# A change to a kernel

A Trainium2 kernel in raw Bass. Each change is traced through the code before it is run; then its result is given, and at the end why.

## The inputs

From the reference program:

~~~python
D_MODEL = 1024
BATCH = 1
SEQ = 256
DEPTH = 2
DEC_BATCH = 1
DEC_SEQ = 64
PAST_LEN = 256
CHUNK = 64
Q_BLOCK = 128
EPS = 1e-6
NEG_INF = -1e30
H_A = 4
DK_A = 32
DV_A = 64
GLA_RANK = 16
GLA_TAU = 16.0
H_D = 4
DK_D = 64
DV_D = 128
H_R = 4
DK_R = 64
DV_R = 64
ROPE_BASE = 10000.0
D_FF = 2816
W_GLA = H_A * DV_A
W_DIFF = H_D * DV_D
W_RET = H_R * DV_R
D_MIX = W_GLA + W_DIFF + W_RET
IN_SPLITS = (GLA_RANK, H_A * DK_A, H_A * DK_A, W_GLA, W_GLA,
             2 * H_D * DK_D, 2 * H_D * DK_D, W_DIFF,
             H_R * DK_R, H_R * DK_R, W_RET, W_RET)
D_IN = 3344
kernel_name = 'hymba_gla_diff_retention_macaron_step'
_drawn_inputs = setup_inputs
def setup_inputs(seed: int = 0) -> dict:
    key = jax.random.key(seed)
    ks = jax.random.split(key, 24)
    f32 = jnp.float32
    def nrm(k, shape, scale):
        return jax.random.normal(k, shape, f32) * scale
    def gain(k, shape):
        return 1.0 + 0.05 * jax.random.normal(k, shape, f32)
    return {
        'x_prompt': nrm(ks[0], (BATCH, SEQ, D_MODEL), 1.0),
        'x_sample': nrm(ks[1], (DEC_BATCH, DEC_SEQ, D_MODEL), 1.0),
        'cache_diff_k': nrm(ks[2], (DEPTH, DEC_BATCH, PAST_LEN, H_D, 2 * DK_D), 1.0),
        'cache_diff_v': nrm(ks[3], (DEPTH, DEC_BATCH, PAST_LEN, H_D, DV_D), 1.0),
        'state_gla': nrm(ks[4], (DEPTH, DEC_BATCH, H_A, DK_A, DV_A), 1.0),
        'state_ret': nrm(ks[5], (DEPTH, DEC_BATCH, H_R, DK_R, DV_R), 1.0),
        'ffn1_norm_pre': gain(ks[6], (DEPTH, D_MODEL)),
        'ffn1_w_up': nrm(ks[7], (DEPTH, D_MODEL, 2 * D_FF), D_MODEL ** -0.5),
        'ffn1_w_down': nrm(ks[8], (DEPTH, D_FF, D_MODEL), D_FF ** -0.5),
        'ffn1_norm_post': gain(ks[9], (DEPTH, D_MODEL)),
        'mix_norm_pre': gain(ks[10], (DEPTH, D_MODEL)),
        'w_in': nrm(ks[11], (DEPTH, D_MODEL, D_IN), D_MODEL ** -0.5),
        'w_gla_a2': nrm(ks[12], (DEPTH, GLA_RANK, H_A * DK_A), GLA_RANK ** -0.5),
        'b_gla_a': nrm(ks[13], (DEPTH, H_A * DK_A), 0.1),
        'gla_norm': gain(ks[14], (DEPTH, H_A, DV_A)),
        'diff_lambda': nrm(ks[15], (DEPTH, 4, DK_D), 0.1),
        'diff_subln': gain(ks[16], (DEPTH, DV_D)),
        'ret_norm': gain(ks[17], (DEPTH, H_R, DV_R)),
        'w_out': nrm(ks[18], (DEPTH, D_MIX, D_MODEL), D_MIX ** -0.5),
        'mix_norm_post': gain(ks[19], (DEPTH, D_MODEL)),
        'ffn2_norm_pre': gain(ks[20], (DEPTH, D_MODEL)),
        'ffn2_w_up': nrm(ks[21], (DEPTH, D_MODEL, 2 * D_FF), D_MODEL ** -0.5),
        'ffn2_w_down': nrm(ks[22], (DEPTH, D_FF, D_MODEL), D_FF ** -0.5),
        'ffn2_norm_post': gain(ks[23], (DEPTH, D_MODEL)),
    }
def setup_inputs(seed=0):
    import zlib
    import numpy as np
    out = dict(_drawn_inputs(seed))
    spreads = {}
    factors = {'diff_lambda': 3.473}
    for name, (base, spread) in spreads.items():
        noise = np.random.default_rng([zlib.crc32(name.encode()), seed]).standard_normal(out[name].shape)
        drawn = base * np.exp(spread * noise) if base else spread * noise
        out[name] = jnp.asarray(drawn.astype(out[name].dtype))
    for name, factor in factors.items():
        out[name] = (out[name] * factor).astype(out[name].dtype)
    return out
~~~

## The kernel

This version passes the check below. Parts that the changes do not touch are left out, as marked.

~~~python
from contextlib import ExitStack
import numpy as np
import concourse.bass as bass
from concourse import mybir
F32 = mybir.dt.float32
F32R = mybir.dt.float32r
U8 = mybir.dt.uint8
ACT = mybir.ActivationFunctionType
ALU = mybir.AluOpType
AX = mybir.AxisListType
P = 128
DEPTH, D, D_FF, D_IN = 2, 1024, 2816, 3344
T_P, T_S, PAST = 256, 64, 256
T = T_P + T_S
KD = D // P
KF = D_FF // P
TOK = (0, 128, 192)
EPS = 1e-6
RANK, H, DK_A, DV_A, DK_D, DV_D, DK_R, DV_R = 16, 4, 32, 64, 64, 128, 64, 64
C_BIAS, C_GLA, C_ATT, C_RET, C_LAM, C_ATT1, C_MAPS = 0, 1, 3, 4, 6, 7, 8
PARAMS = 6 * KD + 9
ROW_B = 6 * 2 * KD
ROW_GLA, ROW_ATT, ROW_RET = ROW_B + 2, ROW_B + 6, ROW_B + 8
ROWS = ROW_B + 12
THIRD = ((0, 8), (8, 15), (15, 22))
N_UP, N_DOWN, N_MIX, N_OUT = 2 * KF, 3 * KD, 27, KD
U_F1, U_MIX = 0, N_UP + N_DOWN
U_OUT = U_MIX + N_MIX
U_F2 = U_OUT + N_OUT
UNITS = U_F2 + N_UP + N_DOWN
SLOTS = 6
X_IN_BANK = (4, 5, 7)
X_BANK, Y_BANK = (0, 1, 4, 5, 7, 6), (0, 1, 4, 5, 7, 2)
G_F1, G_MIX = 0, KF + KD
G_OUT = G_MIX + N_MIX
G_F2 = G_OUT + N_OUT
GROUPS = G_F2 + KF + KD
GQ, GK, GV, RQ, RK, RV, GR, RG = 0, 1, 2, 4, 6, 8, 22, 24
DQ, DKK, DV = (10, 13, 16, 19), (11, 14, 17, 20), (12, 15, 18, 21)
NZ = 26
W_IN_TILE = (0, 1, 2, 3, 18, 19, 20, 21, 22, 23, 6, 10, 14, 7, 11, 15, 8, 12, 16, 9, 13, 17, 4, 5, 24, 25)
ROW_AT = {0: (0, 2), 1: (2, 2), 6: (4, 2), 7: (6, 2), 2: (8, 1), 3: (9, 1)}
HEAD_ORDER = (2, 3, 4, 5, 0, 1, 6, 7)
STAT_OF = {"b": 4, "c": 5}
STAT_BANK = {"b": 4, "c": 6}
LEVELS = (128, 64, 32, 16, 8, 4, 2, 1, 0)
SPLITS = DKK + DV + (GV, GV + 1, RV, RV + 1)
ATT = [(h, b) for h in range(H) for b in range(3)]
KEYS = (1, 2, 3)
BIAS_AT = (0, 128, 384)
OPENING = 4
PIECES = 8
G_BANK = tuple(v if v < OPENING + 2 else (v - OPENING - 2) % 3 for v in range(N_MIX))
G_PRIOR = tuple(max([w for w in range(v) if G_BANK[w] == G_BANK[v]], default=None) for v in range(N_MIX))
def tile_steps(v, *cuts):
    at = (0,) + cuts + (KD,)
    return [("part", v, a, b) for a, b in zip(at, at[1:])]
P8 = {v: tile_steps(v, 4) for v in range(OPENING, N_MIX)}
SCHEDULE = (
# ... lines 60 to 156 left out
MILESTONES = milestones()
READER = {"tok": ("act", "tok"), "rot": ("dve", "rot"), "ret_kt": ("act", "ret_kt"), "ketok": ("act", "ketok"), "ret_s": ("dve", "ret_s"),
          "ret_state": ("dve", "ret_state"), "ret_o": ("dve", "ret_o"), "ret_mu": ("dve", "ret_xc"), "stat": ("act", "sqrt_")}
SHARED = [(kind, "" if not arg else arg[0]) for kind, *arg in SCHEDULE
          if kind in READER and (kind, *arg) not in (("rot", 0), ("rot", 1), ("stat", "b"), ("stat", "c"))]
ROT_BANK = (6, 7, 3, 3)
def constants():
    parts, at = [], {}
    def add(name, a):
        at[name] = (sum(x.shape[1] for x in parts), a.shape[1])
        parts.append(a.astype(np.float32))
# ... lines 168 to 172 left out
    add("lam", np.tile(np.concatenate([lam, 1.0 - lam])[None, :], (P, 1)))
# ... lines 174 to 198 left out
    def bias(qp, kp):
        return np.where(kp[None, :] // 64 <= qp[:, None] // 64, -np.abs(qp[:, None] - kp[None, :]), -1e30)
# ... lines 201 to 221 left out
def build(nc, ins, outs, table_at):
    ctx = ExitStack()
    with ctx:
        def sb(name, shape, dt=F32):
            return ctx.enter_context(nc.sbuf_tensor(name, shape, dt))
        def sem(name):
            return ctx.enter_context(nc.semaphore(name))
        raw0 = (nc.sbuf_base + 31) // 32 * 32
        raw = [sb(f"raw{s}", [P, KD * P]) for s in range(SLOTS)]
        w_h = [sb(f"w_h{s}", [P, KD * P], F32R) for s in range(SLOTS)]
        w_l = [nc.alloc_sbuf_tensor_at(f"w_l{s}", [P, KD * P], F32R, offset=raw0 + s * 4 * KD * P) for s in range(SLOTS)]
        x = sb("x", [P, KD, T])
        y = sb("y", [P, KD, T])
        NCONST = sum(n for _, n in table_at.values())
        FIRST = table_at["rot"][0]
        N_PAR = 16 * 10
        NCONST -= 8 * P
        const = sb("const", [P, NCONST])
# ... lines 240 to 254 left out
        def placer(start):
            here = [start]
            def place(name, shape, dt=F32):
                size = (1 if dt == U8 else 4) * int(np.prod(shape[1:]))
                t = nc.alloc_sbuf_tensor_at(name, shape, dt, offset=here[0])
                here[0] += (size + 31) // 32 * 32
                return t
            return place, here
# ... lines 263 to 267 left out
        hid_h = place("hid_h", [P, KF, T], F32R)
# ... lines 269 to 315 left out
        ps = ctx.enter_context(nc.psum_tensor("ps", [P, 8, 512], F32))
        ps_g, ps_m = ps[:, 0:4, :], ps[:, 4:8, :]
        ps_stat, ps_rs = ps[:, 6, :], ps[:, 7, :]
        x_out = const[:, table_at["cos"][0]:table_at["cos"][0] + 3 * D].rearrange("p (i c) -> p i c", i=3)
        def half(i, hf):
            return i, slice(hf * 512, hf * 512 + 512)
        def slot(l, u):
            return (l * UNITS + u) % SLOTS
        def C(name):
            a, n = table_at[name]
            return const[:, a:a + n]
# ... lines 327 to 333 left out
        w_hi, w_lo, w_used = sem("w_hi"), sem("w_lo"), sem("w_used")
# ... lines 335 to 337 left out
        xn_hi, xn_lo = sem("xn_hi"), sem("xn_lo")
# ... lines 339 to 363 left out
        def mark(who, instruction, name):
            reached[who] = reached[who] % len(MILESTONES[who]) + 1
            assert place_of[who][name] == reached[who], (who, name, MILESTONES[who][reached[who] - 1])
            instruction.then_inc(mix[who], 1)
        def after(e, l, who, name):
            e.wait_ge(mix[who], l * len(MILESTONES[who]) + place_of[who][name])
        def then_pass(e):
            e.sem_inc(passed, 1)
# ... lines 372 to 374 left out
        def _(sp):
            def load(l, u, s, src, k):
                sp.wait_ge(w_used, l * UNITS + u + 1)
                sp.dma_start(raw[s][:, 0:k * P].rearrange("p (k c) -> p k c", k=k), src).then_inc(raw_in[s], 16)
            def columns(w, l, c, r0=0, r1=D):
                return w[l, r0:r1, c].rearrange("(k p) c -> p k c", p=P)
            def up_pair(l, u0, w_up, q, i):
                for g in range(2):
                    u = 2 * q + g
                    load(l, 6 * i + (u0 + u), slot(l, u0 + u), columns(w_up, l, bass.ds(3 * P * i + (g * D_FF + q * P), P)), KD)
            def ffn(l, u0, w_up, w_down):
                with sp.Fori(0, KF // 3) as i:
                    for q in range(3):
                        up_pair(l, u0, w_up, q, i)
                up_pair(l, u0, w_up, 0, KF // 3)
                with sp.Fori(0, KD // 2) as i:
                    for b in range(2):
                        for t, (a, z_) in enumerate(THIRD):
                            u = u0 + N_UP + 3 * b + t
                            load(l, 6 * i + u, slot(l, u), columns(w_down, l, bass.ds(2 * P * i + b * P, P), a * P, z_ * P), z_ - a)
            sp.dma_start(x_in[:, 0:2, :], ins["x_prompt"][0].rearrange("(i p) c -> p i c", p=P)).then_inc(x_loaded, 16)
            sp.dma_start(x_in[0:64, 2, :], ins["x_prompt"][0, TOK[2]:T_P, :]).then_inc(x_loaded, 16)
            sp.dma_start(x_in[64:128, 2, :], ins["x_sample"][0]).then_inc(x_loaded, 16)
            for l in range(DEPTH):
                ffn(l, U_F1, ins["ffn1_w_up"], ins["ffn1_w_down"])
                for v in range(N_MIX):
                    c = 0 if v == 0 else RANK + W_IN_TILE[v - 1] * P
                    load(l, U_MIX + v, slot(l, U_MIX + v), columns(ins["w_in"], l, slice(c, c + P)), KD)
                for v in range(N_OUT):
                    load(l, U_OUT + v, slot(l, U_OUT + v), columns(ins["w_out"], l, slice(v * P, v * P + P)), KD)
                ffn(l, U_F2, ins["ffn2_w_up"], ins["ffn2_w_down"])
            for hf in range(2):
                r, c = half(0, hf)
                sp.wait_ge(y_rows, 2 * hf + 1)
                sp.dma_start(outs["y_prompt"][0, r * P:(r + 1) * P, c], x_out[:, r, c]).then_inc(y_stored, 16)
            for hf in range(2):
                r, c = half(2, hf)
                sp.wait_ge(y_last, hf + 1)
                sp.dma_start(outs["y_sample"][0, :, c], x_out[64:128, r, c]).then_inc(y_stored, 16)
        def landed(l, u):
            return 16 * ((l * UNITS + u) // SLOTS + 1)
        def blocks_of(u):
            if U_F1 + N_UP <= u < U_MIX or U_F2 + N_UP <= u < UNITS:
                a, z_ = THIRD[(u - (U_F1 if u < U_MIX else U_F2) - N_UP) % 3]
                return z_ - a
            return KD
        def hi(act, l, u, i=0):
            if u >= UNITS:
                l, u = l + 1, u - UNITS
            if l < DEPTH:
                s, cols = slot(l, u), blocks_of(u) * P
                act.wait_ge(raw_in[s], 16 * i + landed(l, u))
                act.activation(w_h[s][:, 0:cols], raw[s][:, 0:cols], ACT.Copy).then_inc(w_hi, 1)
        def lo(dve, l, u, i=0):
            if u >= UNITS:
                l, u = l + 1, u - UNITS
            if l < DEPTH:
                s, cols = slot(l, u), blocks_of(u) * P
                dve.wait_ge(w_hi, 6 * i + (l * UNITS + u + 1))
                dve.tensor_tensor(w_l[s][:, 0:cols], raw[s][:, 0:cols], w_h[s][:, 0:cols], ALU.subtract).then_inc(w_lo, 1)
        @block.gpsimd
        def _(pool):
            def add_y(l, m):
                for k in range(1, KD):
                    pool.wait_ge(y_norm, (l * 3 + m) * KD + k + 1)
                    pool.tensor_tensor(x[:, k, :], x[:, k, :], y[:, k, :], ALU.add).then_inc(x_new, 1)
            def sum_x(l, n):
                for k in range(5, KD):
                    pool.wait_ge(sq_x, (l * 3 + n) * KD + k + 1)
                    if k > 5:
                        pool.wait_ge(x_add, (l * 3 + n) * 2 + k - 5)
                    i = pool.tensor_tensor(ssum_x[:, :], y[:, 4, :] if k == 5 else ssum_x[:, :], y[:, k, :], ALU.add)
                    i.then_inc(x_add if k < KD - 1 else x_sum_hi, 1)
            def dist(l, n):
                c = LEVELS[n]
                cols = slice(0, T_P if c >= 64 else T)
                if n >= 2:
                    after(pool, l, "pool", f"qk{n - 2}")
                else:
                    after(pool, l, "dve", "decay")
                v = decay[:, cols].rearrange("p (b c) -> p b c", c=2 * c)
                mark("pool", pool.tensor_tensor(wgt[n % 2][:, cols].rearrange("p (b c) -> p b c", c=2 * c), v,
                                                v[:, :, c - 1:c].broadcast_to([P, v.shape[1], 2 * c]), ALU.subtract), f"dist{n}")
            def qk(l, n):
                cols = slice(0, T_P if LEVELS[n] >= 64 else T)
                after(pool, l, "act", f"weight{n}")
                if n >= 2:
                    after(pool, l, "pe", f"level{n - 2}")
                w = wgt[n % 2][:, cols].rearrange("p (o t) -> p o t", o=1)
                mark("pool", pool.tensor_tensor(qk_w[n % 2][:, :, cols], z[:, GQ:GQ + 2, cols], w.broadcast_to([P, 2, w.shape[2]]),
                                                ALU.mult), f"qk{n}")
            for v in range(2):
                lo(pool, 0, v)
            for l in range(DEPTH):
                sum_x(l, 0)
                if l == 0:
                    for i in range(PIECES):
                        pool.wait_ge(w_used, SLOTS + 8 + 5 * i)
                        a, b = FIRST + i * (NCONST - FIRST) // PIECES, FIRST + (i + 1) * (NCONST - FIRST) // PIECES
                        pool.dma_start(const[:, a:b], ins["tables"][:, a:b]).then_inc(tables_loaded, 16)
                    pool.dma_start(pick[0:44, :, :].rearrange("p a b -> p (a b)"), ins["tables"][0:44, NCONST:]).then_inc(pick_loaded, 16)
                    pool.wait_ge(w_used, SLOTS + 8 + 5 * PIECES)
                    pool.dma_start(mask[:, :], ins["masks"]).then_inc(masks_loaded, 16)
                pool.wait_ge(w_used, SLOTS + l * UNITS + U_MIX)
                then_pass(pool)
                pool.dma_start(kc_raw, ins["cache_diff_k"][bass.ds(l, 1), 0].rearrange("a (i p) h d -> p (a i) (h d)", p=P)
# ... lines 481 to 522 left out
                        after(pool, l, "dve", "ret_state")
                        then_pass(pool)
                        for i, name in enumerate(("prompt", "sample")):
                            pool.dma_start(outs[f"state_ret_{name}"][bass.ds(l, 1), 0].rearrange("a (j h) d v -> (a h d) j v", j=2),
                                           st_r[:, i, :, :]).then_inc(st_stored, 16)
                add_y(l, 1)
                sum_x(l, 2)
                if l < DEPTH - 1:
                    add_y(l, 2)
            for hf in range(2):
                r, c = half(2, hf)
                pool.wait_ge(y_scaled, hf + 1)
                pool.tensor_tensor(x_out[:, r, c], x_out[:, r, c], x_in[:, r, c], ALU.add).then_inc(y_last, 1)
            pool.wait_ge(kv_stored, DEPTH * 4 * 16)
            pool.wait_ge(st_stored, DEPTH * 4 * 16)
        @block.tensor
        def _(pe):
            pe.sem_inc(w_used, SLOTS)
            def product(out, s, blk, xh, xl, first, last):
                w = slice(blk * P, blk * P + P)
                pe.matmul(out, w_h[s][:, w], xl, start=first, stop=False)
                pe.matmul(out, w_l[s][:, w], xh, start=False, stop=False)
                return pe.matmul(out, w_h[s][:, w], xh, start=False, stop=last)
            def tile_part(s, bank, k0, k1, order=range(KD), xh=xn_h, xl=xn_l):
                for i in range(k0, k1):
                    k = order[i]
                    mm = product(ps[:, bank, 0:T], s, k, xh[:, k, :], xl[:, k, :], i == 0, i == KD - 1)
                if k1 == KD:
                    mm.then_inc(w_used, 1)
            def opening_step(l, u0, n, i, order=range(KD), xh=xn_h, xl=xn_l):
                pe.wait_ge(xn_lo, (l * 4 + n) * KD + i + 1)
                for t in range(OPENING):
                    if i == 0:
                        pe.wait_ge(w_lo, l * UNITS + u0 + t + 1)
                    tile_part(slot(l, u0 + t), t, i, i + 1, order, xh, xl)
            def opening(l, u0, n, m):
                for i in range(KD // 2):
                    opening_step(l, u0, n, i)
                for t in range(OPENING):
                    if t == OPENING - 1:
                        stat_x(l, m)
                    for i in range(KD // 2, KD):
                        if t == 0:
                            pe.wait_ge(xn_lo, (l * 4 + n) * KD + i + 1)
                        tile_part(slot(l, u0 + t), t, i, i + 1)
            def stat_x(l, m):
                pe.wait_ge(x_sum, l * 3 + m + 1)
                pe.matmul(ps_stat[:, 0:T], C("ones").broadcast_to([P, P]), ssum[:, :], start=True, stop=True).then_inc(x_stat, 1)
            def stat_y(l, m):
                pe.wait_ge(y_acc, (l * 3 + m + 1) * (KD - 1) + 2)
                for i in range(3):
                    pe.matmul(ps_stat[:, i:i + 1], ssum[:, TOK[i]:TOK[i] + P], C("ones")[:, 0:1], start=i == 0, stop=False,
                              skip_group_check=True)
                pe.wait_ge(y_sq, (l * 3 + m + 1) * KD)
                for i in range(3):
                    mm = pe.matmul(ps_stat[:, i:i + 1], sq[1][:, TOK[i]:TOK[i] + P], C("ones")[:, 0:1], start=False, stop=True,
                                   skip_group_check=True)
                mm.then_inc(ss_mm, 1)
            def spread(l, m):
                pe.wait_ge(inv_out, l * 3 + m + 1)
                for i in range(3):
                    mm = pe.matmul(ps_rs[:, TOK[i]:TOK[i] + P], inv[:, i:i + 1].broadcast_to([P, P]), C("ident"),
                                   start=True, stop=True)
                mm.then_inc(rs_mm, 1)
            def keep_busy(n):
                for _ in range(n):
                    pe.matmul(ps_stat[:, 128:384], C("ident"), const[:, 0:256], start=True, stop=True, skip_group_check=True)
            def ffn(l, u0, g0, norm, n, m):
                def up_pair(i, q, free):
                    pe.wait_ge(w_lo, 6 * i + (l * UNITS + u0 + 2 * q + 2))
                    if free:
                        pe.wait_ge(evac, 3 * i + (l * GROUPS + g0 + q - 2))
                    for g in range(2):
                        tile_part(slot(l, u0 + 2 * q + g), 2 * q + g, 0, KD)
                opening(l, u0, n, m)
                up_pair(0, 2, False)
                with pe.Fori(1, KF // 3) as i:
                    for q in range(3):
                        up_pair(i, q, True)
                up_pair(KF // 3, 0, True)
                def down_pair(i):
                    for b in range(2):
                        pe.wait_ge(evac, 2 * i + (l * GROUPS + g0 + KF + b - 1))
                        for t, (a, z_) in enumerate(THIRD):
                            u = u0 + N_UP + 3 * b + t
                            pe.wait_ge(w_lo, 6 * i + (l * UNITS + u + 1))
                            pe.wait_ge(hid_lo, (l * 2 + norm // 4) * KF + z_)
                            for k in range(a, z_):
                                mm = product(ps[:, 2 + b, 0:T], slot(l, u), k - a, hid_h[:, k, :], hid_l[:, k, :], k == 0, k == KF - 1)
                            mm.then_inc(w_used, 1)
                with pe.Fori(0, KD // 2 - 1) as i:
                    down_pair(i)
                last = l == DEPTH - 1 and norm == 4
                if last:
                    pe.wait_ge(evac, l * GROUPS + g0 + KF)
                    turned(x, X_BANK, 0, KD, x_turn)
                down_pair(KD // 2 - 1)
                stat_y(l, norm // 2)
                if last:
                    pe.wait_ge(evac, l * GROUPS + g0 + KF + KD - 1)
                    pe.wait_ge(x_turned, 6)
                    turned(y, Y_BANK, 0, KD - 1, y_turn)
                    pe.wait_ge(evac, l * GROUPS + g0 + KF + KD)
                    turned(y, Y_BANK, KD - 1, KD, y_turn)
                else:
                    spread(l, norm // 2)
                    keep_busy(6)
            def turned(t, banks, k0, k1, done):
                for k in range(k0, k1):
                    for i in range(3):
                        mm = pe.transpose(ps[:, banks[2 * i + k // 4], (k % 4) * P:(k % 4) * P + P], t[:, k, TOK[i]:TOK[i] + P],
                                          C("ident"))
                    if k % 4 == 3:
                        mm.then_inc(done, 1)
            pe.wait_ge(x_loaded, 4 * 16)
            for k in range(KD):
                if k >= 3:
                    pe.wait_ge(x_new, k - 2)
                for i in range(3):
                    mm = pe.transpose(ps[:, X_IN_BANK[k % 3], TOK[i]:TOK[i] + P], x_in[:, i, k * P:(k + 1) * P], C("ident"))
                mm.then_inc(x_mm, 1)
                if k == 1:
                    pe.wait_ge(par_loaded, N_PAR)
                    pe.transpose(ps_m[:, 2, 0:ROWS], par_in[0:ROWS, :], C("ident")[0:ROWS, 0:ROWS]
                                 ).then_inc(par_mm, 1)
            half_rows = lambda h: slice(64 * (h % 2), 64 * (h % 2) + 64)
            def heads_out(bank, j, sc, v_tok, s0, q0):
                pair = (2 * j, 2 * j + 1)
                out = lambda h: ps[half_rows(h), bank, :]
                v = lambda h, i: v_tok[:, i, h * 64:(h + 1) * 64]
                s = lambda h: sc[:, h, :, :].rearrange("p b c -> p (b c)")
                for h in pair:
                    pe.matmul(out(h)[:, 0:256], v(h, 0), s(h)[:, 256:512], start=True, stop=False, skip_group_check=True)
                for h in pair:
                    pe.matmul(out(h)[:, 128:256], v(h, 1), s(h)[:, 0:128], start=False, stop=False, skip_group_check=True)
                for h in pair:
                    pe.matmul(out(h)[:, 256:320], v(h, 2), s(h)[:, 192:256], start=False, stop=False, skip_group_check=True)
                for h in pair:
                    mm = pe.matmul(out(h)[:, 256:320], s0(h), q0(h), start=False, stop=True, skip_group_check=True)
                return mm
            def shared_free(l, kind, n=""):
                i = SHARED.index((kind, n))
                if i:
                    who, name = READER[SHARED[i - 1][0]]
                    after(pe, l, who, f"{name}{SHARED[i - 1][1]}")
                else:
                    pe.wait_ge(evac, l * GROUPS + G_MIX + OPENING)
            def mixer_step(l, kind, n):
                bank3 = ps[:, 3, :]
                if kind == "past":
                    pe.wait_ge(past_in, (l + 1) * 64)
                    pe.wait_ge(evac, l * GROUPS + G_MIX + OPENING + n + 1)
                    for h in range(H):
                        mm = pe.transpose(ps_m[:, n, h * P:(h + 1) * P], kc_raw[:, n, h * P:(h + 1) * P], C("ident"))
                    mark("pe", mm, f"kct{n}")
                elif kind == "logit":
# ... lines 679 to 682 left out
                elif kind == "tok":
                    pe.wait_ge(evac, l * GROUPS + G_MIX + SPLITS[n] + 2)
                    shared_free(l, kind, n)
                    for i in range(3):
                        mm = pe.transpose(bank3[:, i * P:(i + 1) * P], z[:, SPLITS[n], TOK[i]:TOK[i] + P], C("ident"))
                    mark("pe", mm, f"tok{n}")
                elif kind == "level":
# ... lines 690 to 702 left out
                    for tile, at, b in todo:
                        for h in range(H):
                            r = slice(h * 32, h * 32 + 32)
                            if n == 0:
                                out, k, q = ps_m[:, h, 3 * P:4 * P], slice(0, P), slice(P, 2 * P)
                            else:
                                s0 = TOK[tile] + 64 * b
                                t0 = s0 + 64 if n == 1 else s0
                                out, k, q = ps_m[64 * b:64 * b + 64, h, 64 * at:64 * at + 64], slice(s0, s0 + 64), slice(t0, t0 + 64)
                            mm = pe.matmul(out, ks[r, k], qs[r, q], start=True, stop=True, skip_group_check=True)
                    mark("pe", mm, f"level{n}")
                elif kind == "ketok":
                    after(pe, l, "dve", "k_end")
                    shared_free(l, kind)
                    for i in range(3):
                        mm = pe.transpose(bank3[:, i * P:(i + 1) * P], qk_w[0][:, 1, TOK[i]:TOK[i] + P], C("ident"))
                    mark("pe", mm, "ketok")
                elif kind == "gla_state":
# ... lines 721 to 724 left out
                    mark("pe", pe.matmul(ps[:, 4, 256:512], gk_tok[64:128, 2, :], gv_tok[64:128, 2, :], start=True, stop=True,
                                         skip_group_check=True), "gla_state")
                elif kind == "gla_o":
                    after(pe, l, "act", "placed")
                    rows = lambda h: slice(h * 32, h * 32 + 32)
                    mark("pe", heads_out(5 + n, n, scores, gv_tok, lambda h: s0_a[rows(h), :], lambda h: q_s[rows(h), :]), f"gla_o{n}")
                elif kind == "rot":
# ... lines 732 to 738 left out
                elif kind == "ret_s":
# ... lines 740 to 742 left out
                    q, k = z[:, RQ + n, :], z[:, RK + n, :]
                    for at, w, si, ti, st in ((256, 256, 0, 0, True), (0, 128, P, P, False), (128, 128, TOK[2], TOK[2], False)):
                        for hh, bank in ((0, 3), (1, 7)):
                            r = half_rows(hh)
# ... lines 747 to 755 left out
                elif kind == "ret_state":
# ... lines 757 to 759 left out
                    for j in range(2):
                        c = slice(j * P, (j + 1) * P)
                        for i in range(2):
                            pe.matmul(bank3[:, 2 * j * P:(2 * j + 1) * P], rk_tok[:, i, c], rv_tok[:, i, c], start=i == 0, stop=i == 1,
                                      skip_group_check=True)
                        mm = pe.matmul(bank3[:, (2 * j + 1) * P:(2 * j + 2) * P], rk_tok[64:128, 2, c], rv_tok[64:128, 2, c],
                                       start=True, stop=True, skip_group_check=True)
                    mark("pe", mm, "ret_state")
                elif kind == "ret_o":
# ... lines 769 to 776 left out
                elif kind == "att_s":
# ... lines 778 to 785 left out
                    else:
                        for at, w in ((0, PAST), (PAST, P)):
                            for m in range(2):
                                r = half_rows(m)
                                kk = z[r, DKK[h], TOK[2]:T] if at else kc_t[r, h, :]
                                mm = pe.matmul(ps[r, 4, at:at + w], z[r, DQ[h], T_P:T], kk, start=True, stop=True,
                                               skip_group_check=True)
                    mark("pe", mm, f"att_s{n}")
                elif kind == "att_t":
                    after(pe, l, "dve", f"att_a{n}")
                    after(pe, l, *(("act", f"att_t{n - 1}") if n else ("dve", "gla_o1")))
                    for kt in range(KEYS[ATT[n][1]]):
                        p = probs[:, n % 2, kt * P:(kt + 1) * P]
                        if ATT[n][1] < 2:
                            mm = pe.transpose(ps[:, 6, kt * P:(kt + 1) * P], p, C("ident"))
                        else:
                            mm = pe.matmul(ps[:, 6, kt * P:kt * P + T_S], p, C("fold"), start=True, stop=True)
                    mark("pe", mm, f"att_t{n}")
                elif kind == "att_o":
# ... lines 805 to 809 left out
                    for kt in range(KEYS[b]):
                        v = vc[:, kt, h * P:(h + 1) * P] if b == 2 and kt < 2 else dv_tok[:, kt, h, :]
                        o, w = (slice(b * P, (b + 1) * P), P) if b < 2 else (slice(T_P, T), T_S)
                        mm = pe.matmul(ps[:, 7, o], v, probs_t[:, kt, 0:w], start=b == 0, stop=kt == b, skip_group_check=True)
                    mark("pe", mm, f"att_o{n}")
                elif kind == "stat":
# ... lines 816 to 827 left out
                    else:
                        for i in range(3):
                            mm = pe.matmul(ps[:, STAT_BANK[n], T + i:T + i + 1], z[:, STAT_OF[n], TOK[i]:TOK[i] + P], C("head128"), start=True, stop=True,
                                           skip_group_check=True)
                    mark("pe", mm, f"ms_{n}")
                elif kind == "spread":
# ... lines 834 to 839 left out
                    else:
                        for i in range(3):
                            mm = pe.matmul(ps[:, bank, TOK[i]:TOK[i] + P], inv_h[:, n - 4, i:i + 1].broadcast_to([P, P]), C("ident"),
                                           start=True, stop=True)
                    mark("pe", mm, f"spread{n}")
                elif kind == "out":
                    if n == 0:
                        pe.wait_ge(evac, l * GROUPS + G_MIX + N_MIX)
                        after(pe, l, "act", "tok7")
                    opening_step(l, U_OUT, 2, n, HEAD_ORDER, xw_h, xw_l)
            for l in range(DEPTH):
                ffn(l, U_F1, G_F1, 0, 0, 0)
                opening(l, U_MIX, 1, 1)
                pe.wait_ge(tables_loaded, PIECES * 16)
                pe.wait_ge(pick_loaded, 16)
                for kind, *arg in SCHEDULE:
                    if kind == "part":
                        v, k0, k1 = arg
                        if k0 == 0:
                            pe.wait_ge(w_lo, l * UNITS + U_MIX + v + 1)
                            if G_PRIOR[v] is not None:
                                pe.wait_ge(evac, l * GROUPS + G_MIX + G_PRIOR[v] + 1)
                        tile_part(slot(l, U_MIX + v), G_BANK[v], k0, k1)
                    else:
                        mixer_step(l, kind, arg[0] if arg else None)
                for v in range(OPENING, N_OUT):
                    pe.wait_ge(w_lo, l * UNITS + U_OUT + v + 1)
                    if v >= 6:
                        pe.wait_ge(evac, l * GROUPS + G_OUT + v - 5)
                    tile_part(slot(l, U_OUT + v), v % 6, 0, KD, HEAD_ORDER, xw_h, xw_l)
                stat_y(l, 1)
                spread(l, 1)
                keep_busy(6)
                ffn(l, U_F2, G_F2, 4, 3, 2)
        @block.scalar
        def _(act):
            act.dma_start(const[:, 0:FIRST], ins["tables"][:, 0:FIRST]).then_inc(x_loaded, 16)
            norms = ("ffn1_norm_pre", "ffn1_norm_post", "mix_norm_pre", "mix_norm_post", "ffn2_norm_pre", "ffn2_norm_post")
            for n, name in enumerate(norms):
                r = n * DEPTH * KD
                act.dma_start(par_in[r:r + DEPTH * KD, :], ins[name].rearrange("l (k p) -> (l k) p", p=P)).then_inc(par_loaded, 16)
            act.dma_start(par_in[ROW_B:ROW_B + DEPTH, :], ins["b_gla_a"]).then_inc(par_loaded, 16)
            act.dma_start(par_in[ROW_GLA:ROW_GLA + 2 * DEPTH, :], ins["gla_norm"].rearrange("l (j h) v -> (l j) (h v)", j=2)
                          ).then_inc(par_loaded, 16)
            act.dma_start(par_in[ROW_ATT:ROW_ATT + DEPTH, :], ins["diff_subln"]).then_inc(par_loaded, 16)
            act.dma_start(par_in[ROW_RET:ROW_RET + 2 * DEPTH, :], ins["ret_norm"].rearrange("l (j h) v -> (l j) (h v)", j=2)
                          ).then_inc(par_loaded, 16)
            act.dma_start(a2[:, :, :], ins["w_gla_a2"].rearrange("l r c -> r l c")).then_inc(lam_loaded, 16)
            act.dma_start(lam_in[:, :, :, :].rearrange("p l a b -> p (l a b)"),
                          ins["diff_lambda"].rearrange("(o l) a b -> o (l a b)", o=1).broadcast_to([P, DEPTH * 4 * DK_D])
                          ).then_inc(lam_loaded, 16)
            def tile(t, k):
                return t[:, k, :] if isinstance(k, int) else t[:, bass.ds(k, 1), :].rearrange("p a t -> p (a t)")
            def split_hi(l, n, k, src, gain):
                scale = 1.0 if gain is None else gains[l][:, gain, k:k + 1]
                dst = xw_h if gain is None else xn_h
                act.activation(dst[:, k, :], src[:, k, :], ACT.Copy, scale=scale).then_inc(xn_hi, 1)
            def root_x(l, m):
                act.wait_ge(x_stat, l * 3 + m + 1)
                act.activation(sq[0][:, :], ps_stat[:, 0:T], ACT.Sqrt, scale=1.0 / D).then_inc(x_root, 1)
            def root_y(l, m, half):
                act.wait_ge(ss_mm, l * 3 + m + 1)
                act.activation(var[:, 0:3], ps_stat[:, 0:3], ACT.Sqrt, scale=(4.0 if half else 1.0) / D).then_inc(ss_sqrt, 1)
            def pre(l, n, norm, m, u0):
                def square(k):
                    act.activation(y[:, k, :], x[:, k, :], ACT.Square).then_inc(sq_x, 1)
# ... lines 906 to 917 left out
            def y_tile(l, m, i, phase, bank, b, gain, used):
                act.wait_ge(w_used, used)
                act.wait_ge(y_acc, l * 3 * (KD - 1) + (m + (phase * (KD - 1) + 1)))
                act.activation(sq[b][:, :], ps[:, bank, 0:T], ACT.Square).then_inc(y_sq, 1)
                scale = gains[l][:, gain, m:m + 1] if i is None else gains[l][:, gain, bass.ds(m, 1)]
                act.activation(tile(y, m), ps[:, bank, 0:T], ACT.Copy, scale=scale).then_inc(evac, 1)
            def ffn(l, u0, norm, n):
                f, phase = norm // 4, norm // 2
                pre(l, n, norm, phase, u0)
                act.preload_act_table(ACT.Silu)
                def up_step(i, q, ahead, late):
                    for u in ahead:
                        hi(act, l, u0 + u, i)
                    v = 3 * i + q
                    act.wait_ge(up_mul, v + (l * 2 + f) * KF + 1)
                    act.activation(gate[q][:, :], gate[q][:, :], ACT.Silu).then_inc(silu, 1)
                    for u in late:
                        hi(act, l, u0 + u, i)
                    act.wait_ge(prod, v + (l * 2 + f) * KF + 1)
                    act.activation(tile(hid_h, v), up[q][:, :], ACT.Copy).then_inc(hid_hi, 1)
                up_step(0, 0, (6, 7), ())
                up_step(0, 1, (8,), ())
                up_step(0, 2, (9,), (10,))
                with act.Fori(1, KF // 3 - 1) as i:
                    for q in range(3):
                        up_step(i, q, (2 * q + 5,), (2 * q + 6,))
                for v in range(KF - 4, KF):
                    s, u = v % 3, u0 + 2 * v
                    hi(act, l, u + 5)
                    act.wait_ge(up_mul, (l * 2 + f) * KF + v + 1)
                    act.activation(gate[s][:, :], gate[s][:, :], ACT.Silu).then_inc(silu, 1)
                    hi(act, l, u + 6)
                    act.wait_ge(prod, (l * 2 + f) * KF + v + 1)
                    act.activation(hid_h[:, v, :], up[s][:, :], ACT.Copy).then_inc(hid_hi, 1)
                d0 = u0 + N_UP
                with act.Fori(0, KD // 2 - 1) as i:
                    for b in range(2):
                        for t in range(2):
                            hi(act, l, d0 + 3 * b + t + 5, i)
                        y_tile(l, 2 * i + b, i, phase, 2 + b, b, norm + 1, 6 * i + (SLOTS + l * UNITS + d0 + 3 * b + 3))
                        hi(act, l, d0 + 3 * b + 7, i)
                m = KD - 2
                last = l == DEPTH - 1 and f == 1
                if last:
                    for hf in range(2):
                        act.wait_ge(x_turn, hf + 1)
                        for i in range(3):
                            r, c = half(i, hf)
                            act.activation(x_out[:, r, c], ps[:, X_BANK[2 * i + hf], :], ACT.Copy).then_inc(x_turned, 1)
                for t in range(2):
                    hi(act, l, d0 + 3 * m + t + 5)
                y_tile(l, m, None, phase, 2, 0, norm + 1, SLOTS + l * UNITS + d0 + 3 * m + 3)
                for t in range(3):
                    hi(act, l, d0 + 3 * m + t + 7)
                act.preload_act_table(ACT.Sqrt)
                y_tile(l, m + 1, None, phase, 3, 1, norm + 1, SLOTS + l * UNITS + d0 + 3 * m + 6)
                root_y(l, phase, True)
# ... lines 975 to 1108 left out
        def _(dve):
# ... lines 1110 to 1123 left out
            def lambda_sums():
                dve.wait_ge(lam_loaded, 32)
                lam_v = lam_in[:, :, :, :].rearrange("p l (a b) d -> p (l a) b d", b=2)
                dve.tensor_tensor(lam_p[:, :, :], lam_v[:, :, 0, :], lam_v[:, :, 1, :], ALU.mult)
                for l in range(DEPTH):
                    dve.tensor_scalar(smalls[l][:, C_ATT1:C_ATT1 + 1], smalls[l][:, C_ATT:C_ATT + 1],
                                      C("lam")[:, DEPTH + l:DEPTH + l + 1], None, ALU.mult)
                dve.drain()
                dve.tensor_reduce(lam_e[:, :], lam_p[:, :, :], axis=AX.X, op=ALU.add).then_inc(lam_s, 1)
# ... lines 1133 to 1145 left out
            def tile(t, k):
                return t[:, k, :] if isinstance(k, int) else t[:, bass.ds(k, 1), :].rearrange("p a t -> p (a t)")
            def split_lo(l, n, k, src, gain, at):
                dve.wait_ge(xn_hi, l * 32 + (8 * n + at + 1))
                if gain is None:
                    i = dve.tensor_tensor(xw_l[:, k, :], src[:, k, :], xw_h[:, k, :], ALU.subtract)
                else:
                    i = dve.scalar_tensor_tensor(xn_l[:, k, :], src[:, k, :], gains[l][:, gain, k:k + 1], xn_h[:, k, :],
                                                 ALU.mult, ALU.subtract)
                i.then_inc(xn_lo, 1)
            def root_y(l, m):
                dve.wait_ge(ss_sqrt, l * 3 + m + 1)
                dve.reciprocal(inv[:, 0:3], var[:, 0:3]).then_inc(inv_out, 1)
                dve.wait_ge(rs_mm, l * 3 + m + 1)
            def add_first(k):
                dve.tensor_tensor(y[:, k, :], y[:, k, :], ps_rs[:, 0:T], ALU.mult).then_inc(y_norm, 1)
# ... lines 1162 to 1177 left out
            def sum_x(l, m):
                dve.wait_ge(sq_x, (l * 3 + m) * KD + 4)
                dve.scalar_tensor_tensor(ssum[:, :], y[:, 0, :], D * EPS / P, y[:, 1, :], ALU.add, ALU.add)
                dve.drain()
                dve.tensor_tensor(ssum[:, :], ssum[:, :], y[:, 2, :], ALU.add)
                dve.drain()
                dve.tensor_tensor(ssum[:, :], ssum[:, :], y[:, 3, :], ALU.add)
                dve.drain()
                dve.wait_ge(x_sum_hi, l * 3 + m + 1)
                dve.tensor_tensor(ssum[:, :], ssum[:, :], ssum_x[:, :], ALU.add).then_inc(x_sum, 1)
            def root_x(l, m):
                dve.wait_ge(x_root, l * 3 + m + 1)
                dve.reciprocal(rs[:, :], sq[0][:, :])
                dve.drain()
            def begin(l, n, norm, m, u0, update):
                post(l, n, norm, update)
                sum_x(l, m)
                for v in (4, 5):
                    lo(dve, l, u0 + v)
                root_x(l, m)
                if l == 0 and n == 0:
                    lambda_sums()
            def add_square(l, m, phase, b):
                dve.drain()
                dve.wait_ge(y_sq, l * 3 * KD + (m + (phase * KD + 1)))
                dve.tensor_tensor(ssum[:, :], ssum[:, :], sq[b][:, :], ALU.add).then_inc(y_acc, 1)
            def ffn(l, u0, g0, norm):
                f, phase = norm // 4, norm // 2
                def up_step(i, q, ahead, late):
                    v = 3 * i + q
                    dve.wait_ge(w_used, 6 * i + (SLOTS + l * UNITS + u0 + 2 * q + 2))
                    dve.tensor_tensor(gate[q][:, :], ps[:, 2 * q, 0:T], rs[:, :], ALU.mult).then_inc(up_mul, 1)
                    dve.tensor_tensor(up[q][:, :], ps[:, 2 * q + 1, 0:T], rs[:, :], ALU.mult).then_inc(evac, 1)
                    for u in ahead:
                        lo(dve, l, u0 + u, i)
                    dve.drain()
                    dve.wait_ge(silu, v + (l * 2 + f) * KF + 1)
                    dve.tensor_tensor(up[q][:, :], up[q][:, :], gate[q][:, :], ALU.mult).then_inc(prod, 1)
                    for u in late:
                        lo(dve, l, u0 + u, i)
                    dve.wait_ge(hid_hi, v + (l * 2 + f) * KF + 1)
                    dve.tensor_tensor(tile(hid_l, v), up[q][:, :], tile(hid_h, v), ALU.subtract).then_inc(hid_lo, 1)
                up_step(0, 0, (6, 7), ())
                up_step(0, 1, (8,), ())
                up_step(0, 2, (9,), (10,))
                with dve.Fori(1, KF // 3 - 1) as i:
                    for q in range(3):
                        up_step(i, q, (2 * q + 5,), (2 * q + 6,))
                for v in range(KF - 4, KF):
                    s, u = v % 3, u0 + 2 * v
                    dve.wait_ge(w_used, SLOTS + l * UNITS + u + 2)
                    dve.tensor_tensor(gate[s][:, :], ps[:, 2 * s, 0:T], rs[:, :], ALU.mult).then_inc(up_mul, 1)
                    dve.tensor_tensor(up[s][:, :], ps[:, 2 * s + 1, 0:T], rs[:, :], ALU.mult).then_inc(evac, 1)
                    lo(dve, l, u + 5)
                    dve.drain()
                    dve.wait_ge(silu, (l * 2 + f) * KF + v + 1)
                    dve.tensor_tensor(up[s][:, :], up[s][:, :], gate[s][:, :], ALU.mult).then_inc(prod, 1)
                    lo(dve, l, u + 6)
                    dve.wait_ge(hid_hi, (l * 2 + f) * KF + v + 1)
                    dve.tensor_tensor(hid_l[:, v, :], up[s][:, :], hid_h[:, v, :], ALU.subtract).then_inc(hid_lo, 1)
                dve.memset(ssum[:, :], D * EPS / P)
                d0 = u0 + N_UP
                with dve.Fori(0, KD // 2 - 1) as i:
                    for b in range(2):
                        for t in range(2):
                            lo(dve, l, d0 + 3 * b + t + 5, i)
                        add_square(l, 2 * i + b, phase, b)
                        lo(dve, l, d0 + 3 * b + 7, i)
                m = KD - 2
                for t in range(2):
                    lo(dve, l, d0 + 3 * m + t + 5)
                add_square(l, m, phase, 0)
                for t in range(3):
                    lo(dve, l, d0 + 3 * m + t + 7)
                if l == DEPTH - 1 and f == 1:
                    rows_out(l, phase)
                else:
                    root_y(l, phase)
                    dve.wait_ge(evac, l * GROUPS + g0 + KF + KD)
            def rows_out(l, m):
                dve.wait_ge(ss_sqrt, l * 3 + m + 1)
                dve.reciprocal(inv[:, 0:3], var[:, 0:3]).then_inc(inv_out, 1)
                dve.drain()
                dve.wait_ge(x_turned, 6)
                for hf in range(2):
                    dve.wait_ge(y_turn, hf + 1)
                    for i in range(2):
                        r, c = half(i, hf)
                        dve.scalar_tensor_tensor(x_out[:, r, c], ps[:, Y_BANK[2 * i + hf], :], inv[:, i:i + 1], x_out[:, r, c],
                                                 ALU.mult, ALU.add).then_inc(y_rows, 1)
# ... lines 1268 to 1425 left out
            for l in range(DEPTH):
# ... lines 1427 to 1433 left out
                def z_tile(v):
                    src = ps[:, G_BANK[v], 0:T]
                    scale = DK_A ** -0.5 if v - 1 == GQ else 0.125 if v - 1 in DQ + (RK, RK + 1) else None
                    dve.wait_ge(w_used, SLOTS + l * UNITS + U_MIX + v + 1)
                    if v == 0:
                        dve.tensor_tensor(alr[0:RANK, :], src[0:RANK, :], rs[0:RANK, :], ALU.mult).then_inc(evac, 1)
                    elif scale is None:
                        dve.tensor_tensor(z[:, v - 1, :], src, rs[:, :], ALU.mult).then_inc(evac, 1)
                    else:
                        dve.scalar_tensor_tensor(z[:, v - 1, :], src, scale, rs[:, :], ALU.mult, ALU.mult).then_inc(evac, 1)
# ... lines 1444 to 1471 left out
_INS = ["x_prompt", "x_sample", "cache_diff_k", "cache_diff_v", "state_gla", "state_ret",
# ... lines 1473 to 1475 left out
_OUTS = {
# ... lines 1477 to 1482 left out
def kernel(**inputs):
# ... lines 1484 to 1490 left out
    for name in _INS + ["tables", "masks"]:
        a = _np.ascontiguousarray(tables if name == "tables" else masks if name == "masks" else inputs[name])
        arrays[f"in_{name}_dram"] = a
        ins[name] = nc.dram_tensor(f"in_{name}_dram", a.shape, _mybir.dt.from_np(a.dtype), kind="ExternalInput").ap()
    for name, shape in _OUTS.items():
        outs[name] = nc.dram_tensor(f"out_{name}_dram", shape, F32, kind="ExternalOutput").ap()
# ... lines 1497 to 1500 left out
~~~

## The check

Each version is built for the chip and then run in the instruction-level simulator with its race detector on. The run must end, and the outputs must be finite and agree with the reference within bounds. A version can fail by a data race, a semaphore race, a deadlock, NaN or inf, wrong values, a read of memory that it has not written, or a refusal by the build. The simulator fills memory that was never written with NaN and refuses most reads of bytes that still belong to an earlier tile.

## Change 1, to the kernel above

~~~diff
--- before.py
+++ after.py
@@ -550,11 +550,21 @@
                 if k1 == KD:
                     mm.then_inc(w_used, 1)
             def opening_step(l, u0, n, i, order=range(KD), xh=xn_h, xl=xn_l):
-                pe.wait_ge(xn_lo, (l * 4 + n) * KD + i + 1)
+                k = order[i]
+                w = slice(k * P, k * P + P)
+                pe.wait_ge(xn_hi, (l * 4 + n) * KD + i + 1)
                 for t in range(OPENING):
                     if i == 0:
                         pe.wait_ge(w_lo, l * UNITS + u0 + t + 1)
-                    tile_part(slot(l, u0 + t), t, i, i + 1, order, xh, xl)
+                    out, s = ps[:, t, 0:T], slot(l, u0 + t)
+                    pe.matmul(out, w_l[s][:, w], xh[:, k, :], start=i == 0, stop=False)
+                    pe.matmul(out, w_h[s][:, w], xh[:, k, :], start=False, stop=False)
+                pe.wait_ge(xn_lo, (l * 4 + n) * KD + i + 1)
+                for t in range(OPENING):
+                    s = slot(l, u0 + t)
+                    mm = pe.matmul(ps[:, t, 0:T], w_h[s][:, w], xl[:, k, :], start=False, stop=i == KD - 1)
+                    if i == KD - 1:
+                        mm.then_inc(w_used, 1)
             def opening(l, u0, n, m):
                 for i in range(KD // 2):
                     opening_step(l, u0, n, i)
@@ -584,9 +594,10 @@
                     mm = pe.matmul(ps_rs[:, TOK[i]:TOK[i] + P], inv[:, i:i + 1].broadcast_to([P, P]), C("ident"),
                                    start=True, stop=True)
                 mm.then_inc(rs_mm, 1)
-            def keep_busy(n):
-                for _ in range(n):
-                    pe.matmul(ps_stat[:, 128:384], C("ident"), const[:, 0:256], start=True, stop=True, skip_group_check=True)
+            def keep_busy():
+                wide = hid_h[:, 4:6, :].rearrange("p k t -> p (k t)")[:, 0:512]
+                for k in range(6):
+                    pe.matmul(ps_stat, hid_h[:, k % 2, 0:P], wide, start=True, stop=True, skip_group_check=True)
             def ffn(l, u0, g0, norm, n, m):
                 def up_pair(i, q, free):
                     pe.wait_ge(w_lo, 6 * i + (l * UNITS + u0 + 2 * q + 2))
@@ -626,7 +637,7 @@
                     turned(y, Y_BANK, KD - 1, KD, y_turn)
                 else:
                     spread(l, norm // 2)
-                    keep_busy(6)
+                    keep_busy()
             def turned(t, banks, k0, k1, done):
                 for k in range(k0, k1):
                     for i in range(3):
@@ -869,7 +880,7 @@
                     tile_part(slot(l, U_OUT + v), v % 6, 0, KD, HEAD_ORDER, xw_h, xw_l)
                 stat_y(l, 1)
                 spread(l, 1)
-                keep_busy(6)
+                keep_busy()
                 ffn(l, U_F2, G_F2, 4, 3, 2)
         @block.scalar
         def _(act):
~~~

### Trace

1. The diff, hunk by hunk.
   - `opening_step`: the first wait moves from `xn_lo` to `xn_hi`. The three matmuls per tile become w_l·xh and w_h·xh for four tiles, then an `xn_lo` wait, then w_h·xl for four tiles. It touches PSUM banks 0 to 3, `w_h`, `w_l`, `xn_h`/`xw_h`, `xn_l`/`xw_l` and `w_used`.
   - `keep_busy`: six matmuls now read `hid_h` (stationary tiles 0 and 1, columns 0:128; moving 512 elements from tile 4). They write all 512 columns of bank 6 instead of columns 128:384.
   - Two call sites drop the argument.

2. Does the `xn_hi` count name the right tile? The new wait is `(l * 4 + n) * KD + i + 1`. `split_lo` waits for `l * 32 + (8 * n + at + 1)`. With KD = 8 these agree: l=0,n=0,i=0 gives 1; l=0,n=1,i=3 gives 12; l=1,n=2,i=7 gives 56. `split_hi` increments once, on the activation that writes `dst[:, k, :]`. For n=2 the PE takes `order[i]` from `HEAD_ORDER`. The ACT calls that choose k for each position are in omitted lines. The DVE's own read of `xw_h[:, k, :]` relies on the same position count, so the numbering is one scheme.

3. Are the weights ready for the first matmul? At i=0 each t waits `w_lo >= l*UNITS + u0 + t + 1`. `lo` waits `w_hi` for that unit before subtracting, so both halves exist. For i=1 to 3 the waits already passed. The second loop reads only `w_h` of the same slots. Closed by `dve.wait_ge(w_hi, ...)` in `lo`, which the Pool's two calls share.

4. Accumulation. Bank t at i=0: w_l·xh has `start=True`, w_h·xh has `start=False`, then w_h·xl has `start=False`. Four groups are open in four different banks. The Trainium skill's PSUM page states that a first_mm clear covers only the 2 KiB bank holding the output, so bank 1's start leaves bank 0's bits alone. At a middle trip, i=2, every start is False. In `opening`, steps i=0..3 use the new form and i=4..7 use `tile_part` with `i == 0` false and stop at i=7. The sum has the same three products, only reordered, in fp32.

5. `w_used`. In `opening` it still comes from `tile_part` with k1=8, once per tile. In the "out" path, i=7 increments in the second loop for t=0..3, on the last read of each slot. Four increments as before, and in tile order. Tile t's w_l reads come earlier in the same in-order matmul stream, so a DMA refilling the slot's `raw` bytes is still behind them.

6. What else did the old early `xn_lo` wait cover? It put DVE progress ahead of the first write to banks 0 to 3.
   - First FFN, l=0: the input transposes use banks 4, 5 and 7 and the parameters use bank 6, so banks 0 to 3 are fresh.
   - Opening of the mix, and of the later FFNs: the preceding tiles in banks 0 to 3 were read either by DVE up steps, covered by the `evac` waits before the down tiles, or by ACT `y_tile`. `spread` waits `inv_out`, the DVE increments that after `ss_sqrt`, and ACT raises that after its last `y_tile`. These readers are ordered without `xn_lo`.
   - "out", n=0: `pe.wait_ge(evac, l * GROUPS + G_MIX + N_MIX)` covers all z tiles in banks 0 to 2, and `after(pe, l, "act", "tok7")` covers that bank-3 reader. Whether `spread` or another helper has a DVE reader in banks 0 to 3 after that cannot be read here; the bank choice for `spread` is left out. Each `w_lo` wait remains too.

7. Does an earlier PE read of `xn_h` break a writer? PE reads start earlier, after the write's own increment. Their end is still before the `w_used` increments that follow. No later writer moved.

8. `keep_busy` output. `ps_stat` is [128, 512] fp32, 2 KiB, one bank; N=512 is the limit and legal. Columns 0:128 and 384:512 are new. Columns 0:3 hold the sum of squares for `root_y`. ACT reads them before `ss_sqrt`, and `spread` waited `inv_out`. Attention scores once used columns 384:512 at level 0 and att_t used columns within 0:320. The old call already wrote the same bank and quadrants, so the bank-level access set is unchanged, and the level data feeds results long finished. The next `stat_x` starts afresh with `start=True`.

9. `keep_busy` operands. `hid_h` is [128, 22, 320] F32R. Tiles 4:6 flatten to 640 elements, and 0:512 is inside. The stationary slice is 128 by 128. Both are F32R as in `product`, where `hid_h` is already a moving operand and `w_h` a stationary one; SBUF operands are legal for both roles.

10. After an FFN: was `hid_h` written before? `down_pair` waited `hid_lo` for z_=22, and `hid_lo` follows `hid_hi` in the DVE. All tiles exist. The next FFN's ACT writes to `hid_h` need `up_mul`, which needs PE tiles issued after `keep_busy`; matmuls complete in order. Ordered.

11. Can the mixer overwrite those bytes during `keep_busy`? `hid_h` is placed by `alloc_sbuf_tensor_at` through `placer`, which allows mixer tensors to share the space. The Pool starts its cache DMA after `pool.wait_ge(w_used, SLOTS + l * UNITS + U_MIX)`, a value met by the final down tile, before `keep_busy`. If `kc_raw` or another early load covered tiles 0, 1, 4 or part of 5, its DMA would race the new reads. The offsets are in the omitted lines. Tensors written by `z_tile` would instead be safe, since those writes need mixer `w_used` values issued after `keep_busy`. The printed lines do not show an overlap with the early DMA.

12. The middle call, after `spread(l, 1)`: the bytes under `hid_h` may then carry mixer data. Are they written and quiet? FFN1 wrote every `hid_h` byte, so they are never untouched memory. Mixer writers whose results reach the "out" tiles are ordered through `xn_hi`/`xn_lo`, `w_used` and `inv_out`. A late writer with no such chain would be an exposure, and the layout is not visible. The product would stay in bank 6, which nobody reads before `stat_x` overwrites its columns.

13. Cycles. `xn_hi` precedes `xn_lo` for the same tile, so the early wait is weaker, and the second is the old one. The second loop adds no wait before w_l·xh, so no new cycle arises.

14. Weighing. The opening split closes on counts, flags and increments. The riskiest new access is `keep_busy` reading `hid_h` when the cache DMA may already be running. For bytes that stay FFN-owned it closes on the in-order matmuls before the next `up_mul`; for shared bytes it hangs on an unseen offset. The choice of tiles 0, 1 and 4:6 is consistent with quiet bytes but proves nothing. With no fault shown, the forecast is a pass, with a data race as the main alternative.

Verdict before the run: it passes the check (chance of passing: 57 in 100).

### Result

The version read memory that it had not written, or went out of bounds.

~~~text
RuntimeError: Attempt to read data for sbuf tensor hid_h_57 (id: 40) accessed memory that's potentially conflicting with
  - xw_h_70 (line 281, 
~~~

## Trying a fix

The message says that a read through `hid_h` meets bytes that belong to `xw_h`; 281 is on the line naming `xw_h`, and the text is cut after it. The two are likely placed over the same bytes. FFN1 writes `hid_h`; the mixer then writes `xw_h`, read by the "out" tiles. After `stat_y(l, 1)` and `spread(l, 1)`, the changed `keep_busy()` reads `hid_h` before FFN2 rewrites it. The old call read `const`. Earlier FFN1 writes do not make the later owner's bytes readable as `hid_h`. The middle call needs a source valid and quiet then. `xw_h` fits: all its tiles were just read and its next overlay writers follow FFN2's products. The other call follows a fully written `hid_h`, so only the source at the middle call changes.

~~~diff
--- before.py
+++ after.py
@@ -595,8 +595,8 @@
                                    start=True, stop=True)
                 mm.then_inc(rs_mm, 1)
-            def keep_busy():
-                wide = hid_h[:, 4:6, :].rearrange("p k t -> p (k t)")[:, 0:512]
+            def keep_busy(src):
+                wide = src[:, 4:6, :].rearrange("p k t -> p (k t)")[:, 0:512]
                 for k in range(6):
-                    pe.matmul(ps_stat, hid_h[:, k % 2, 0:P], wide, start=True, stop=True, skip_group_check=True)
+                    pe.matmul(ps_stat, src[:, k % 2, 0:P], wide, start=True, stop=True, skip_group_check=True)
             def ffn(l, u0, g0, norm, n, m):
                 def up_pair(i, q, free):
@@ -638,5 +638,5 @@
                 else:
                     spread(l, norm // 2)
-                    keep_busy()
+                    keep_busy(hid_h)
             def turned(t, banks, k0, k1, done):
                 for k in range(k0, k1):
@@ -881,5 +881,5 @@
                 stat_y(l, 1)
                 spread(l, 1)
-                keep_busy()
+                keep_busy(xw_h)
                 ffn(l, U_F2, G_F2, 4, 3, 2)
         @block.scalar
~~~

The middle call reads `xw_h`, whose eight tiles the PE has already waited for and used. FFN2 writes `hid_h` only after products issued behind `keep_busy`, so order holds. Matmul sizes, bank and counts stay. The likely shape and F32R type of `xw_h` rest on left-out lines. The remaining risk is a race between the call after FFN1 and an early cache DMA over `hid_h`, which the first fault may have hidden; a pass is more likely. Chance of passing: 77 in 100.

The patched version passed the check.

The pass confirms that the refused read was the one after the mixer and that `hid_h` after an FFN is accepted; the patched version was not run on a chip. The patch cures the fault: the middle call names the tensor whose tiles the PE has just read. Both wide calls stay and no wait is added. On the printed lines no output depends on this product, so the patch makes the read legal for the check and mends no output value. "its next overlay writers follow FFN2's products" is shown only for `hid_h`; for other tensors over `xw_h` it guesses at left-out lines.

## Why change 1 failed

The rule comes from the check: most reads of bytes that belong to another tile are refused, even where an earlier write under the operand's own name once filled them. Before the change `keep_busy` read only `C("ident")` and `const`, so neither call depended on who owned the overlaid bytes.

On a chip the shared operand bytes would likely hold `xw_h` values, and the product goes to bank 6, where the next `stat_x` starts afresh with `start=True`. The printed lines therefore show only the checker objecting; not run.

The trace in hindsight. Step 12 went wrong. It reached the right call and wrote "FFN1 wrote every `hid_h` byte, so they are never untouched memory", then asked only whether the bytes were quiet. It assumed that having been written once under `hid_h` is enough, while the check also refuses bytes holding another tile's data.

Step 11 had already noted that mixer tensors may share the space through `placer`, and `split_hi` shows `xw_h` written between the two uses. Those facts made the middle call the suspect place, although the offsets are not printed; the old operands `C("ident")` and `const` avoided the question.

Step 14 then ranked a data race as the main alternative, with the cache DMA in view. It called the tile choice "consistent with quiet bytes but proves nothing"; that caveat was right, but it did not send the trace back to the middle call. The patched version still makes the same `hid_h` reads after the FFN and passed, so the suspicion of step 11 did not come true in the check.

To carry over. When a helper with several call sites gets a new operand in overlaid SBUF, ask at each call which tensor name last wrote those bytes; an earlier write under the operand's own name does not close the question.
